# A change to a kernel

A Trainium2 kernel in raw Bass. Each change is traced through the code before it is run; then its result is given, and at the end why.

## The inputs

From the reference program:

~~~python
D_MODEL = 1024
BATCH = 1
SEQ = 512
DEPTH = 1
CHUNK = 64
D_MIX = D_MODEL
HEAD_DIM = 64
N_HEADS_A = 8
N_HEADS_B = 8
D_A = N_HEADS_A * HEAD_DIM
D_B = N_HEADS_B * HEAD_DIM
SG_BLOCK = 128
Q_BLOCK = 128
D_FF = 2816
CONV_W = 3
EPS = 1e-6
D_IN = 2 * D_A + 3 * D_B + N_HEADS_B
D_MIX_2 = D_MODEL
DN_WIDTH = D_MIX_2 // 2
DN_HEAD_K = 128
DN_HEAD_V = 128
DN_HEADS = DN_WIDTH // DN_HEAD_V
CONV_WIDTH = 4
DF_WIDTH = D_MIX_2 - DN_WIDTH
DF_HEAD_QK = 64
DF_HEAD_V = 2 * DF_HEAD_QK
DF_HEADS = DF_WIDTH // DF_HEAD_V
DN_QK = DN_HEADS * DN_HEAD_K
DN_V = DN_HEADS * DN_HEAD_V
DF_QK = DF_HEADS * 2 * DF_HEAD_QK
DF_V = DF_HEADS * DF_HEAD_V
COL_SIZES = (DN_QK, DN_QK, DN_V, DN_V, DN_HEADS, DN_HEADS, DF_QK, DF_QK, DF_V, DF_V)
IN_COLS = sum(COL_SIZES)
COL_OFFSETS = tuple(int(o) for o in np.cumsum(COL_SIZES)[:-1])
_drawn_inputs = setup_inputs
def setup_inputs(seed=0):
    out = dict(first_inputs(seed))
    for name, value in second_inputs(seed + 1).items():
        if name != "x":
            out[name + "_2"] = value
    return out
def setup_inputs(seed=0):
    import zlib
    import numpy as np
    out = dict(_drawn_inputs(seed))
    spreads = {}
    factors = {'norm_mix_g': 2.924,
     'sg_ln_g': 7.09,
     'norm_ffn_g': 4.031,
     'b_conv': 3.631,
     'dn_out_gain_2': 2.917,
     'q_gain_2': 7.882,
     'k_gain_2': 7.853,
     'lambda_q1_2': 6.177,
     'lambda_k1_2': 8.0,
     'df_out_gain_2': 3.71}
    for name, (base, spread) in spreads.items():
        noise = np.random.default_rng([zlib.crc32(name.encode()), seed]).standard_normal(out[name].shape)
        drawn = base * np.exp(spread * noise) if base else spread * noise
        out[name] = __import__('jax').numpy.asarray(drawn.astype(out[name].dtype))
    for name, factor in factors.items():
        out[name] = (out[name] * factor).astype(out[name].dtype)
    return out
~~~

## The kernel

This version passes the check below. Parts that the changes do not touch are left out, as marked.

~~~python
from contextlib import ExitStack
import numpy as np
import concourse.bass as bass
from concourse import mybir
F32 = mybir.dt.float32
F32R = mybir.dt.float32r
ALU = mybir.AluOpType
ACT = mybir.ActivationFunctionType
AX_X = mybir.AxisListType.X
P = 128
T = 512
D = 1024
KC = D // P
# ... lines 14 to 22 left out
U_VB = 0
# ... lines 24 to 36 left out
RING = 4
# ... lines 38 to 52 left out
C_GMIX, C_GFFN, C_GFIN, C_GN2 = (_cols(KC) for _ in range(4))
# ... lines 54 to 57 left out
C_FB, C_ALOG, C_DTB, C_DNG, C_QG, C_KG, C_DFG = (_cols(1) for _ in range(7))
C_LAM = _cols(4)
NPAR = _at
K_ID, K_ONE, K_HALF, K_CAUSAL, K_GNEG, K_LV = 0, 128, 256, 384, 896, 1024
# ... lines 62 to 73 left out
def _attention(heads, score="A", weigh="D", turn="B", attend="C", ahead=None):
    slots = []
    for n in range(NB * heads + 3):
        slot = []
        if 1 <= n <= NB * heads:
            slot.append((weigh, n - 1))
        if n < NB * heads:
            slot.append((score, n))
        if ahead and n % NB == 2 and n // NB + 1 < heads:
            slot.append((ahead, n // NB + 1))
        values = [(attend, (n - 6) // NB)] if n >= 6 and (n - 6) % NB == 0 else []
        turned = [(turn, n - 2)] if 2 <= n < NB * heads + 2 else []
        slots.append(slot + (values + turned if ahead else turned + values))
    return slots
def _flat(slots):
    return [x for slot in slots for x in slot]
# ... lines 90 to 138 left out
def _ring(order):
    out = []
    for what, n in order:
        if what == "kqv" and n:
            out.append(("ring", U_KQV + n + RING - 1))
        out.append((what, n))
        if what in ("qk", "u") and n[1] == 1:
            out.append(("ring", U_QK + MIX1_UNITS.index((what, n[0])) + RING - 1))
        elif what == "gate" and n == 2:
            out.append(("ring", U_WO + RING - 1))
        elif what == "wo" and n in (3, 5):
            out.append(("ring", U_WO + RING + n // 4))
        elif what == "ba":
            out.append(("ring", U_KQV + RING - 1))
        elif what == "dfv" and n % 2 == 1:
            out.append(("ring", U_DFV + n // 2 + RING - 1))
        elif what == "dfqk" and n[0] < 8 and n[1] == 1:
            out.append(("ring", U_DFQK + n[0] + RING - 1))
        elif what == "z" and n[1] == 1:
            out.append(("ring", U_Z + n[0] + RING - 1))
        elif what == "w2" and n == 0:
            out.append(("ring", U_WO2 + RING - 1))
# ... lines 161 to 173 left out
)
PCOL = [P * i * (i + 1) // 2 for i in range(NB)]
PALL = P * NB * (NB + 1) // 2
def build(nc, x_t, wstream, params, consts, sgw_t, sgb, out_t):
    with ExitStack() as ctx:
        here = [16512]
        def place(name, shape, dt, at=None):
            size = 4 * int(np.prod(shape[1:]))
            if at is None:
                at = here[0]
                here[0] += (size + 31) // 32 * 32
            return nc.alloc_sbuf_tensor_at(name, shape, dt, offset=at)
        def sem(name):
            return ctx.enter_context(nc.semaphore(name))
        X_AT = here[0]
        X = place("X", [P, KC, T], F32)
        GH = place("GH", [P, KC, T], F32R)
        GL = place("GL", [P, KC, T], F32R)
        RAW_AT = here[0]
        RAW = place("RAW", [P, RING, 1024], F32)
        LO = place("LO", [P, RING, 1024], F32R, RAW_AT)
# ... lines 195 to 201 stand in the diff
        KB = 1024
        MT = place("MT", [P, 8, T], F32, arena)
        KT1 = place("KT1", [P, 4, T], F32, arena + 16 * KB)
        VB = place("VB", [P, NB, 512], F32, arena + 24 * KB)
        P1 = place("P1", [P, 2, PALL], F32, arena + 32 * KB)
        PT1 = place("PT1", [P, NB, T], F32, arena + 42 * KB)
        NCB = place("NCB", [P, 2, T], F32, arena + 50 * KB)
        NCD = place("NCD", [P, 2, T], F32, arena + 54 * KB)
        FR = place("FR", [P, 3, T], F32, arena + 58 * KB)
        FRP = place("FRP", [P, 2, T], F32R, arena + 58 * KB)
        SGW = place("SGW", [P, 8, P], F32, arena + 64 * KB)
        SGB = place("SGB", [P, 4, P], F32, arena + 68 * KB)
        VA = place("VA", [P, NB, 512], F32, arena + 70 * KB)
        SQV = place("SQV", [P, NB, 512], F32, arena + 78 * KB)
        MH = place("MH", [P, KC, T], F32R, arena + 64 * KB)
        ML = place("ML", [P, KC, T], F32R, arena + 80 * KB)
        AH = place("AH", [P, NFF, T], F32R, arena)
        AL = place("AL", [P, NFF, T], F32R, arena + 44 * KB)
        AB = place("AB", [P, 2, T + 2], F32, arena + 88 * KB)
        YC = place("YC", [P, 2, T], F32, arena + 88 * KB + 4128)
        SQ = place("SQ", [P, 2, T], F32, arena + 96 * KB + 96)
# ... lines 223 to 260 left out
        PS = [ctx.enter_context(nc.psum_tensor(f"bank{b}", [P, 512], F32)) for b in range(8)]
        EPSC = SM[:, 0:4]
# ... lines 263 to 268 left out
        S1 = SM[:, 62:64]
# ... lines 270 to 276 left out
        IDENT, ONES, HALF = (CON[:, c:c + P] for c in (K_ID, K_ONE, K_HALF))
        CAUSAL = CON[:, K_CAUSAL:K_CAUSAL + 512]
        GNEG = CON[:, K_GNEG:K_GNEG + P]
        def level_mask(l):
            return CON[:, K_LV + P * l:K_LV + P * (l + 1)]
        def par(c, n=1, p0=0, p1=P):
            return PAR[p0:p1, c:c + n]
        def heads(ap):
            return ap.rearrange("p (h c) -> p h c", h=4)
        x_landed = [sem(f"x_landed{k}") for k in range(KC)]
        par_landed, con_landed, masks_landed = sem("par_landed"), sem("con_landed"), sem("masks_landed")
        sg_landed = sem("sg_landed")
        w_landed = [sem(f"w_landed{s}") for s in range(RING)]
        hi_landed = [sem(f"hi_landed{s}") for s in range(RING)]
        unit_split, unit_done = sem("unit_split"), sem("unit_done")
        stored, x_spilled = sem("stored"), sem("x_spilled")
        sq_made, sq_added, ss_made = sem("sq_made"), sem("sq_added"), sem("ss_made")
        sqb_made, sqb_added, gg_made = sem("sqb_made"), sem("sqb_added"), sem("gg_made")
        r1_root, r1_made, r1_mm, ms_made = sem("r1_root"), sem("r1_made"), sem("r1_mm"), sem("ms_made")
        mh_made, ml_made = sem("mh_made"), sem("ml_made")
        fh_made, fl_made = sem("fh_made"), sem("fl_made")
        rms_made, rcol_made, rb_mm, rb_ready = sem("rms_made"), sem("rcol_made"), sem("rb_mm"), sem("rb_ready")
# ... lines 299 to 305 stand in the diff
        sgw_masked = sem("sgw_masked")
        idr_made, negc_high, negc_split = sem("idr_made"), sem("negc_high"), sem("negc_split")
        g_high, g_split = sem("g_high"), sem("g_split")
        f_made, f_log, negc_ready = sem("f_made"), sem("f_log"), sem("negc_ready")
        gelu_made = sem("gelu_made")
        ncb_mm, ncb_made = sem("ncb_mm"), sem("ncb_made")
        s_made, max_made, exp_made, p_ready = (sem(n) for n in ("s_made", "max_made", "exp_made", "p_ready"))
        pt_mm, pt_freed, pv_made, attended = (sem(n) for n in ("pt_mm", "pt_freed", "pv_made", "attended"))
        gate_mm, gated = sem("gate_mm"), sem("gated")
        conv_started, conv_made = sem("conv_started"), sem("conv_made")
        silu_ff, ff_made, ah_made, al_made = (sem(n) for n in ("silu_ff", "ff_made", "ah_made", "al_made"))
        down_done, wo_done = sem("down_done"), sem("wo_done")
        lam_prod, lam_mm, lam_exp, lam_made = (sem(n) for n in ("lam_prod", "lam_mm", "lam_exp", "lam_made"))
        ba_v, ba_a = sem("ba_v"), sem("ba_a")
        cv_a, cv_v, cv_s = sem("cv_a"), sem("cv_v"), sem("cv_s")
        cols_mm, cols_made, gcb_mm, gcb_made = (sem(n) for n in ("cols_mm", "cols_made", "gcb_mm", "gcb_made"))
        dfv_freed = sem("dfv_freed")
        l2_sq, l2_mm, l2_rt, l2_rc, l2_bc, l2_made = (
            sem(n) for n in ("l2_sq", "l2_mm", "l2_rt", "l2_rc", "l2_bc", "l2_made"))
        qn_sq, qn_mm, qn_rt, qn_rc, qn_made = (sem(n) for n in ("qn_sq", "qn_mm", "qn_rt", "qn_rc", "qn_made"))
        tk_mm, tv_mm, g_mm, aq_mm = (sem(n) for n in ("tk_mm", "tv_mm", "g_mm", "aq_mm"))
        d_made, d_exp, eg_made, kd_made, vbt_made, nt_made, qe_made = (
            sem(n) for n in ("d_made", "d_exp", "eg_made", "kd_made", "vbt_made", "nt_made", "qe_made"))
        y_mm, ym_made, z_mm, xi_made, xt_mm, xt_made = (
            sem(n) for n in ("y_mm", "ym_made", "z_mm", "xi_made", "xt_mm", "xt_made"))
        u_mm, w_mm, uw_made = sem("u_mm"), sem("w_mm"), sem("uw_made")
        st_made, ws_mm, vn_made, ot_mm, kv_mm, od_made = (
            sem(n) for n in ("st_made", "ws_mm", "vn_made", "ot_mm", "kv_mm", "od_made"))
        ds_mm, dmax, dexp, dw_made = (sem(n) for n in ("ds_mm", "dmax", "dexp", "dw_made"))
        dpt_mm, dpt_freed, dpv_mm, dpv_freed = (sem(n) for n in ("dpt_mm", "dpt_freed", "dpv_mm", "dpv_freed"))
        silu_z = sem("silu_z")
        o_sq, o_mm, o_rt, o_rc, o_bc, o_made = (sem(n) for n in ("o_sq", "o_mm", "o_rt", "o_rc", "o_bc", "o_made"))
        def bank_of(g):
            return PS[g % 2]
        def up_bank(g):
            return PS[g % 4]
        def turn_of(what, n):
            return MIX1_UNITS.index((what, n))
        def out_bank(m):
            return PS[(G_WO2 % 2, 1 - G_WO2 % 2, 6, 7)[m % 4]]
        def out_tile(t):
            return (DQ, QT)[t // 4][:, t % 4, :]
        block = ctx.enter_context(nc.Block())
        @block.sync
# ... lines 350 to 362 stand in the diff
                    sp.dma_start(RAW[:, s, :],
                                 wstream[bass.ds(2 * i + s // 2, 1), :, 1024 * (s % 2):1024 * (s % 2 + 1)]
                                 .rearrange("o p n -> p (o n)")).then_inc(w_landed[s], 16)
            for m in range(KC):
                sp.wait_ge(gemm_freed, G_WO2 + m + 1)
                sp.dma_start(out_t[P * m:P * (m + 1), :], XR[:, m, :]).then_inc(stored, 16)
# ... lines 369 to 377 stand in the diff
                    pool.dma_start(HI[:, s, :],
                                   wstream[bass.ds(2 * i + s // 2, 1), :, 1024 * (s % 2):1024 * (s % 2 + 1)]
                                   .rearrange("o p n -> p (o n)")).then_inc(hi_landed[s], 16)
        @block.tensor
        def _(pe):
            def three(out, w, x, k, first, last, flip=False):
                (wh, wl), (xh, xl) = w, x
                for n, (a, b) in enumerate(((wh, xh), (wh, xl), (wl, xh))):
                    if flip:
                        a, b = b, a
                    mm = pe.matmul(out, a, b, start=(first and n == 0), stop=(last and n == 2))
                return mm
            def ring(u, blk, n=P):
# ... lines 391 to 397 stand in the diff
                    out = bank_of(g)
                for k in ks:
                    pe.wait_ge(made, m0 + k + 1)
                    mm = three(out[:, :], ring(u, k), (high[:, k, :], low[:, k, :]), k, k == 0, k == KC - 1)
                if k == KC - 1:
                    mm.then_inc(unit_done, 1)
            def product_out(m, ks):
                if m < 2:
                    pe.wait_ge(gemm_freed, G_WO2 + m - 1)
                elif m < 4:
                    pe.wait_ge(vn_made, 8)
                    pe.wait_ge(st_made, 9)
                else:
                    pe.wait_ge(gemm_freed, G_WO2 + m - 3)
                if ks[0] == 0:
                    product(U_WO2 + m, G_WO2 + m, fl_made, 0, FH, FL, range(4), out_bank(m))
                if ks[-1] == KC - 1:
                    product(U_WO2 + m, G_WO2 + m, gl_made, 3 * KC - 4, GH, GL, range(4, KC), out_bank(m))
# ... lines 416 to 422 stand in the diff
                            pe.wait_ge(*last_bank)
                        mm = three(PS[banks[b]][:, :], ring(u, k % 2, 512),
                                   (GH[:, k, P * b:P * (b + 1)], GL[:, k, P * b:P * (b + 1)]),
                                   k, k == 0, k == KC - 1, flip=True)
                    if k % 2 == 1:
                        mm.then_inc(unit_done, 1)
            def token_sums(out, src, groups=ONES[:, 0:1]):
                n = groups.shape[1]
                for b in range(NB):
                    mm = pe.matmul(out[:, n * b:n * (b + 1)], src[:, P * b:P * (b + 1)], groups, start=True, stop=True)
                return mm
            def over_rows(out, column):
                for b in range(NB):
                    mm = pe.matmul(out[:, P * b:P * (b + 1)], column(b), IDENT, start=True, stop=True)
                return mm
            def sum_squares(n):
                pe.wait_ge(sq_added, KC * (n + 1))
                token_sums(PS[7], ACC).then_inc(ss_made, 1)
# ... lines 441 to 448 stand in the diff
            spread_rms(0, PS[2])
            pe.wait_ge(va_freed, 2)
            product(U_F, G_F, gl_made, 0)
            def product_mixed(k):
                if k == 0:
# ... lines 454 to 460 stand in the diff
                               k == 0, k == KC - 1)
                    if k == KC - 1 and m < 3:
                        mm.then_inc(wo_done, 1)
                if k % 2 == 1:
                    mm.then_inc(unit_done, 1)
            def one_row(out, rows, h, parts):
                for n in range(2):
                    mm = pe.matmul(out[:, :], IDR[0:rows, h:h + 1].to_broadcast([rows, P]), parts[0:rows, n, :],
                                   start=(n == 0), stop=(n == 1))
                return mm
            def spread_decay(h):
                pe.wait_ge(negc_split, 1)
                if h >= 1:
                    pe.wait_ge(ncb_made, h)
                else:
                    pe.wait_ge(va_freed, 4)
                one_row(PS[7], 8, h, FRP).then_inc(ncb_mm, 1)
            def scores(n):
                h, i = n // NB, n % NB
                r = 64 * (h % 2)
                if i == 0:
# ... lines 482 to 487 left out
            def turn(n):
# ... lines 489 to 517 left out
            for what, n in MIX1_ORDER:
# ... lines 519 to 525 left out
                elif what == "B":
                    turn(n)
                elif what == "C":
                    attend(n)
                elif what == "gate":
                    gate(n)
                elif what == "wo":
                    product_mixed(n)
            pe.wait_ge(ncb_made, 8)
            pe.wait_ge(attended, 4)
            for m in range(4, KC):
                product(U_WO + m, G_WO + m, ml_made, 0, MH, ML, out=PS[m])
            def product_up(q, ks):
                pe.wait_ge(gemm_freed, G_WO + 4)
                product(U_UP + q, G_UP + q, gl_made, KC, ks=ks, out=up_bank(G_UP + q))
            product_up(0, range(KC - 1))
            product_up(1, range(2))
            sum_squares(1)
            product_up(1, range(2, KC - 1))
            spread_rms(1)
            product_up(0, (KC - 1,))
            product_up(1, (KC - 1,))
            for q in (2, 3):
                product_up(q, range(KC))
# ... lines 550 to 556 stand in the diff
                    mm.then_inc(unit_done, 1)
            for m in range(KC):
                pe.wait_ge(gemm_freed, G_DN + m - (1 if m else 3))
                for c in range(NFF):
# ... lines 561 to 567 stand in the diff
                               c == 0, c == NFF - 1)
                    if n % 8 == 7:
                        mm.then_inc(unit_done, 1)
                    elif c == NFF - 1:
                        mm.then_inc(down_done, 1)
            def lam():
                pe.wait_ge(lam_prod, 1)
                pe.matmul(PS[2][:, 0:2], ONES[0:64, :], LP[0:64, :], start=True, stop=True).then_inc(lam_mm, 1)
            def spread_row(h):
                one_row(PS[(2, 3, 7, 2)[h]], 4, h, RSP).then_inc(gcb_mm, 1)
            def rows_to_columns():
                pe.wait_ge(ba_a, 7)
                for b in range(NB):
                    mm = pe.transpose(PS[4][:, P * b:P * (b + 1)], RS[:, P * b:P * (b + 1)], IDENT)
                mm.then_inc(cols_mm, 1)
                pe.wait_ge(rb_ready, 3)
                pe.wait_ge(lam_exp, 1)
                pe.wait_ge(g_split, 1)
                for h in range(3):
                    spread_row(h)
            def head_sums(t):
# ... lines 589 to 602 left out
            def blk(b):
                return slice(P * b, P * (b + 1))
# ... lines 605 to 734 left out
            for what, n in MIX2_ORDER:
# ... lines 736 to 758 left out
                elif what == "dfv":
# ... lines 760 to 763 left out
                    product_tokens(U_DFV, (0, 1, 6, 7), 2 * KC, (n,))
# ... lines 765 to 792 left out
                elif what == "sb":
                    scan_output(n)
                elif what == "A":
                    df_scores(n)
                elif what == "B":
                    df_turn(n)
                elif what == "C":
                    df_attend(n)
                elif what == "z":
                    n, part = n
                    if n == 0:
                        pe.wait_ge(dexp, 32)
                    product(U_Z + n, G_Z + n, gl_made, 2 * KC, ks=range(2 * part, 2 * part + 2))
                elif what == "os":
                    out_sums(n)
                elif what == "og":
                    spread_out(n)
                elif what == "w2":
                    product_out(n, range(4))
            for m in range(KC):
                product_out(m, range(4 if m < 4 else 0, KC))
# ... lines 814 to 822 stand in the diff
                act.activation(SQ[:, 0, :], X[:, k, :], ACT.Square).then_inc(sq_made, 1)
            def root(n):
                act.wait_ge(ss_made, n + 1)
                act.activation(RCOL, PS[7][:, 0:NB], ACT.Sqrt, scale=1.0 / D, bias=EPSC[:, 0:1])\
                   .then_inc(rms_made, 1)
            def keep_rms(n, bank=PS[7]):
                act.wait_ge(rb_mm, n + 1)
                act.activation(RB[:, :], bank[:, :], ACT.Copy).then_inc(rb_ready, 1)
            def high(src, k, gain=None):
                act.activation(GH[:, k, :], src, ACT.Copy, scale=1.0 if gain is None else gain)\
                   .then_inc(gh_made, 1)
# ... lines 834 to 839 stand in the diff
            for e in range(2):
                act.dma_start(SGB[64 * e:64 * e + 64, :, :],
                              sgb[:, e, :].unsqueeze(0).to_broadcast([64, 4, P])).then_inc(sg_landed, 16)
            root(0)
            act.wait_ge(rcol_made, 1)
            act.wait_ge(unit_done, U_VB + 4)
            for b in range(NB):
                act.activation(VB[:, b, :], PS[2 + b][:, :], ACT.Copy, scale=RCOL[:, b:b + 1]).then_inc(vb_freed, 1)
            act.wait_ge(unit_done, U_VA + 4)
            for b, bank in enumerate((0, 1, 6, 7)):
                act.activation(VA[:, b, :], PS[bank][:, :], ACT.Gelu, scale=RCOL[:, b:b + 1]).then_inc(va_freed, 1)
                if b == 1:
                    keep_rms(0, PS[2])
            act.wait_ge(f_made, 1)
            act.activation(FR[0:8, 1, :], FR[0:8, 0, :], ACT.Abs).then_inc(f_log, 1)
            act.wait_ge(f_log, 1)
            act.activation(FR[0:8, 1, :], FR[0:8, 1, :], ACT.Exp, scale=-1.0).then_inc(f_log, 1)
            act.wait_ge(f_log, 2)
            act.activation(FR[0:8, 1, :], FR[0:8, 1, :], ACT.Ln, bias=EPSC[0:8, 3:4]).then_inc(f_log, 1)
            act.activation(IDR[:, :], IDENT[:, 0:8], ACT.Copy).then_inc(idr_made, 1)
            act.wait_ge(negc_ready, 1)
            act.activation(FRP[0:8, 0, :], FR[0:8, 2, :], ACT.Copy).then_inc(negc_high, 1)
            for what, h in MIX1_ORDER:
# ... lines 863 to 866 left out
                elif what == "ln" and n == (1, NB - 1):
                    act.wait_ge(ln_summed, NB)
                    act.activation(LNV, LNV, ACT.Sqrt, scale=1.0 / HD, bias=EPSC[:, 0:1]).then_inc(ln_root, 1)
                elif what == "K":
# ... lines 871 to 873 left out
                    act.activation(NCB[:, h % 2, :], PS[7][:, :], ACT.Copy).then_inc(ncb_made, 1)
# ... lines 875 to 883 left out
                elif what == "B":
# ... lines 885 to 888 left out
                    act.activation(PT1[:, 0:i + 1, P * i:P * (i + 1)],
                                   PS[4 + n % 2][:, 0:P * (i + 1)].rearrange("p (j c) -> p j c", c=P),
                                   ACT.Copy).then_inc(pt_freed, 1)
# ... lines 892 to 895 left out
                elif what == "split":
# ... lines 897 to 900 left out
                    act.activation(MH[:, h, :], MT[:, h, :], ACT.Copy).then_inc(mh_made, 1)
# ... lines 902 to 913 left out
            def high_value(t, tt):
                act.wait_ge(ff_made, t + 1)
                act.activation(AH[:, bass.ds(t, 1), :], PR[:, tt:tt + 1, :], ACT.Copy).then_inc(ah_made, 1)
# ... lines 917 to 939 left out
            act.activation(R1C, PS[7][:, 0:NB], ACT.Sqrt, scale=1.0 / D, bias=EPSC[:, 0:1]).then_inc(r1_root, 1)
            act.wait_ge(ms_made, 1)
            act.activation(RCOL, SS2C, ACT.Sqrt, scale=1.0 / D, bias=EPSC[:, 0:1]).then_inc(rms_made, 1)
            act.wait_ge(rb_mm, 3)
            act.activation(RB[:, :], PS[7][:, :], ACT.Copy).then_inc(rb_ready, 1)
            def rows(stage):
                if stage == 0:
# ... lines 947 to 952 left out
                    act.activation(R2[0:4, :], R2[0:4, :], ACT.Ln, bias=EPSC[0:4, 3:4]).then_inc(ba_a, 1)
                else:
# ... lines 955 to 959 left out
                    act.activation(RSP[0:4, 0, :], RS[0:4, :], ACT.Copy).then_inc(g_high, 1)
            def tile_of(t):
                return (KT, QT, VT)[t // 4][:, t % 4, :]
            for what, n in MIX2_ORDER:
# ... lines 964 to 968 left out
                elif what == "kqv":
                    act.wait_ge(gemm_freed, G_KQV + n + 1)
                    act.activation(tile_of(n), CB[:, n % 2, 3:T + 3], ACT.Copy,
# ... lines 972 to 979 left out
                elif what in ("cols", "cols3"):
                    for h in range(3) if what == "cols" else (3,):
                        act.wait_ge(gcb_mm, h + 1)
                        act.activation(EG[:, h, :], PS[(2, 3, 7, 2)[h]][:, :], ACT.Copy).then_inc(gcb_made, 1)
# ... lines 984 to 987 left out
                elif what == "dfv" and n == KC - 1:
                    act.wait_ge(rcol_made, 3)
                    act.wait_ge(unit_done, U_DFV + 4)
                    for b, bank in enumerate((0, 1, 6, 7)):
                        act.activation(DV[:, b, :], PS[bank][:, :], ACT.Copy, scale=RCOL[:, b:b + 1])\
                           .then_inc(dfv_freed, 1)
                elif what == "l2r":
                    act.wait_ge(l2_mm, 4 * n + 4)
                    act.activation(L2C[:, 4 * n:4 * n + 4, :],
                                   PS[5][:, 16 * n:16 * n + 16].rearrange("p (t b) -> p t b", b=NB), ACT.Sqrt,
                                   scale=1.0 if n == 0 else 128.0,
                                   bias=EPSC[:, 0:1] if n == 0 else EPSC[:, 1:2]).then_inc(l2_rt, 1)
                elif what == "dfqk":
# ... lines 1001 to 1011 left out
                    elif part == 2:
# ... lines 1013 to 1015 left out
                        act.activation(QNR[:, :], bank_of(G_DFQK + m)[:, :], ACT.Sqrt,
                                       scale=1.0 if m % 2 == 0 else 1.0 / HD,
                                       bias=EPSC[:, 2:3] if m % 2 == 0 else EPSC[:, 0:1]).then_inc(qn_rt, 1)
# ... lines 1019 to 1023 left out
                elif what == "X":
                    b, l = n
                    act.wait_ge(xt_mm, step(b, l) + 1)
                    act.activation(XT[:, b % 2, :, :], heads(PS[3 + 2 * (b % 2)][:, :]), ACT.Copy)\
                       .then_inc(xt_made, 1)
                elif what == "W":
                    act.wait_ge(u_mm, n + 1)
                    act.activation(VT[:, :, P * n:P * (n + 1)], heads(PS[2 + 2 * (n % 2)][:, :]), ACT.Copy)\
                       .then_inc(uw_made, 1)
                    act.wait_ge(w_mm, n + 1)
                    act.activation(KT[:, :, P * n:P * (n + 1)], heads(PS[3 + 2 * (n % 2)][:, :]), ACT.Copy)\
                       .then_inc(uw_made, 1)
                elif what == "sb" and n % 2 == 1:
                    act.wait_ge(ot_mm, n + 1)
                    act.activation(QT[:, :, CH * (n - 1):CH * (n + 1)], heads(PS[2][:, :]), ACT.Copy)\
# ... lines 1039 to 1051 left out
                elif what == "B":
# ... lines 1053 to 1056 left out
                    act.activation(PT2[:, 0:i + 1, P * i:P * (i + 1)],
                                   PS[6][:, 0:P * (i + 1)].rearrange("p (j c) -> p j c", c=P),
                                   ACT.Copy).then_inc(dpt_freed, 1)
                elif what == "C":
                    act.wait_ge(dpv_mm, n + 1)
                    act.activation(DQ[:, n, :], PS[7][:, :], ACT.Copy).then_inc(dpv_freed, 1)
# ... lines 1063 to 1075 left out
                elif what == "or":
                    tiles = slice(4 * n, 4 * n + 4)
                    act.wait_ge(o_mm, tiles.stop)
                    act.activation(OC[:, tiles, :], PS[5][:, NB * tiles.start:NB * tiles.stop]
                                   .rearrange("p (t b) -> p t b", b=NB), ACT.Sqrt,
                                   scale=1.0 / P, bias=EPSC[:, 0:1]).then_inc(o_rt, 1)
                elif what == "oh":
                    act.wait_ge(o_made, n + 1)
                    if n < 4:
                        act.wait_ge(dpv_mm, 4)
                        act.wait_ge(dw_made, 16)
                        act.activation(FH[:, n, :], out_tile(n), ACT.Copy).then_inc(fh_made, 1)
                    else:
                        act.wait_ge(unit_done, U_WO2)
                        high(out_tile(n), n)
                    act.dma_start(XR[:, n, :], out_t[P * n:P * (n + 1), :]).then_inc(x_landed[n], 16)
        @block.vector
        def _(dve):
            chain = [0]
            def then(ins):
                chain[0] += 1
                ins.then_inc(v_chain, 1)
                dve.wait_ge(v_chain, chain[0])
# ... lines 1099 to 1105 stand in the diff
                    dve.tensor_tensor(GL[:, k, :], src, GH[:, k, :].bitcast(F32), ALU.subtract).then_inc(gl_made, 1)
                else:
                    dve.scalar_tensor_tensor(GL[:, k, :], src, gain, GH[:, k, :].bitcast(F32),
                                             ALU.mult, ALU.subtract).then_inc(gl_made, 1)
            def add_square(n, k):
                dve.wait_ge(sq_made, KC * n + k + 1)
                if k == 0:
                    if n:
                        dve.wait_ge(ss_made, n)
                    dve.tensor_copy(ACC, SQ[:, 0, :]).then_inc(sq_added, 1)
                else:
                    dve.wait_ge(sq_added, KC * n + k)
                    dve.tensor_tensor(ACC, ACC, SQ[:, 0, :], ALU.add).then_inc(sq_added, 1)
            def invert_rms(n):
                dve.wait_ge(rms_made, n + 1)
                dve.reciprocal(RCOL, RCOL).then_inc(rcol_made, 1)
                dve.wait_ge(rb_ready, n + 1)
            def evacuate(g, unit, out, rows=P):
                dve.wait_ge(unit_done, unit + 1)
# ... lines 1125 to 1138 stand in the diff
            dve.wait_ge(rms_made, 1)
            dve.reciprocal(RCOL, RCOL).then_inc(rcol_made, 1)
            for u in range(U_F, U_F + 4):
                ring_low(u)
            dve.wait_ge(masks_landed, 16)
            dve.wait_ge(sg_landed, 48)
            dve.memset(SGW[64:128, :, 0:64], 0.0).then_inc(sgw_masked, 1)
            def over_group(col):
                return col.unsqueeze(2).to_broadcast([P, 8, HD])
            def layer_norm(stage, b):
                groups = VA[:, b, :].rearrange("p (h d) -> p h d", d=HD)
                mean, deviation = LNS[:, 8 * b:8 * b + 8], LNV[:, 8 * b:8 * b + 8]
                if stage == 0:
                    dve.wait_ge(va_freed, b + 1)
                    then(dve.tensor_reduce(mean, groups, AX_X, ALU.add))
                    then(dve.tensor_scalar(mean, mean, 1.0 / HD, None, ALU.mult))
                    dve.tensor_tensor(groups, groups, over_group(mean), ALU.subtract).then_inc(ln_centered, 1)
                elif stage == 1:
                    dve.wait_ge(ln_squared, b + 1)
                    dve.tensor_reduce(deviation, SQV[:, b, :].rearrange("p (h d) -> p h d", d=HD), AX_X, ALU.add)\
                       .then_inc(ln_summed, 1)
# ... lines 1160 to 1174 left out
            dve.tensor_tensor(FRP[0:8, 1, :], FR[0:8, 2, :], FRP[0:8, 0, :].bitcast(F32), ALU.subtract)\
# ... lines 1176 to 1195 left out
            for what, n in MIX1_ORDER:
                if what == "ring":
                    ring_low(n)
# ... lines 1199 to 1228 left out
                elif what == "split":
                    dve.wait_ge(mh_made, n + 1)
                    dve.tensor_tensor(ML[:, n, :], MT[:, n, :], MH[:, n, :].bitcast(F32), ALU.subtract)\
                       .then_inc(ml_made, 1)
            def add_mixed(m):
                if m < 3:
                    dve.wait_ge(wo_done, m + 1)
                else:
                    dve.wait_ge(unit_done, U_WO + m + 1)
                dve.tensor_tensor(X[:, m, :], X[:, m, :], PS[m][:, :], ALU.add).then_inc(gemm_freed, 1)
            for m in range(4):
                add_mixed(m)
            for m in range(KC):
                if m >= 4:
                    add_mixed(m)
                dve.wait_ge(gemm_freed, G_WO + m + 1)
                low(X[:, m, :], m, 1, par(C_GFFN + m))
                add_square(1, m)
                if m in (0, 2):
                    ring_low(U_WO + 6 + m // 2)
                elif 4 <= m < 7:
                    ring_low(U_UP + m - 4)
            invert_rms(1)
            then(dve.memset(AB[:, :, 0:2], 0.0))
            c0 = chain[0]
# ... lines 1254 to 1261 stand in the diff
                t = 2 * i + tt
                dve.wait_ge(unit_done, 2 * t + (U_UP + gv + 1))
                dve.tensor_tensor(AB[:, gv, 2:T + 2], up_bank(G_UP + 2 * tt + gv)[:, :], RB[:, :], ALU.mult)\
                   .then_inc(gemm_freed, 1)
            def convolved(i, tt, gv):
                t = 2 * i + tt
                dve.wait_ge(gemm_freed, 2 * t + (G_UP + gv + 1))
                dve.wait_ge(conv_started, 2 * t + (gv + 1))
                dve.scalar_tensor_tensor(YC[:, gv, :], AB[:, gv, 1:T + 1],
                                         PAR[:, bass.ds(6 * t + (C_FCW + 3 * gv + 1), 1)], YC[:, gv, :],
                                         ALU.mult, ALU.add).then_inc(v_chain, 1)
                dve.wait_ge(v_chain, 2 * t + (c0 + gv + 1))
                dve.scalar_tensor_tensor(YC[:, gv, :], AB[:, gv, 0:T],
                                         PAR[:, bass.ds(6 * t + (C_FCW + 3 * gv), 1)], YC[:, gv, :],
                                         ALU.mult, ALU.add).then_inc(conv_made, 1)
            def gated_value(i, tt):
                t = 2 * i + tt
                dve.wait_ge(silu_ff, t + 1)
                dve.wait_ge(conv_made, 2 * t + 2)
                dve.tensor_tensor(PR[:, tt, :], YC[:, 0, :], YC[:, 1, :], ALU.mult).then_inc(ff_made, 1)
            def low_value(t, tt):
                dve.wait_ge(ff_made, t + 1)
                dve.wait_ge(ah_made, t + 1)
                dve.tensor_tensor(AL[:, bass.ds(t, 1), :], PR[:, tt:tt + 1, :], AH[:, bass.ds(t, 1), :].bitcast(F32),
                                  ALU.subtract).then_inc(al_made, 1)
# ... lines 1287 to 1302 left out
            ring_low(U_DN + RING - 1)
            ring_low(U_DN + RING)
# ... lines 1305 to 1307 left out
            for m in range(KC):
                for u in range(U_DN + NFF * m // 8, U_DN + NFF * (m + 1) // 8):
                    if U_DN < u < U_BA - 1:
                        ring_low(u + RING)
# ... lines 1312 to 1325 left out
            ring_low(U_BA - 1 + RING)
# ... lines 1327 to 1335 left out
            def rows(stage):
# ... lines 1337 to 1339 left out
                else:
# ... lines 1341 to 1351 left out
                    dve.tensor_tensor(R1[0:4, :].rearrange("p (c n) -> p c n", n=CH),
                                      rows_by_chunk[:, :, CH - 1:CH].to_broadcast([4, T // CH, CH]),
                                      rows_by_chunk, ALU.subtract).then_inc(ba_v, 1)
# ... lines 1355 to 1358 left out
            def block_decays(b):
                dve.wait_ge(gcb_made, 4)
                dve.wait_ge(cols_made, 1)
                then(dve.tensor_tensor(AQK[:, b, :, :], EG[:, :, P * b:P * (b + 1)], over_head(COLS[:, b, 0, :]),
                                       ALU.subtract))
# ... lines 1364 to 1372 left out
            def block_inputs(b):
                s = b % 2
                A, B = (heads(PS[n + 2 * s][:, :]) for n in (2, 3))
                cols = slice(P * b, P * (b + 1))
# ... lines 1377 to 1383 left out
            def masked_y(b, l):
# ... lines 1385 to 1390 left out
                if l == 0:
                    dve.wait_ge(ym_made, step(b, l) + 1)
                    dve.tensor_tensor(XI[:, b % 2, :, :], IDENT.unsqueeze(1).to_broadcast([P, 4, P]),
                                      YM[:, b % 2, :, :], ALU.subtract).then_inc(xi_made, 1)
            def next_inverse(b, l):
                dve.wait_ge(z_mm, (b // 2) * 2 * (LEVELS - 1) + 2 * (l - 1) + b % 2 + 1)
                dve.wait_ge(xi_made, step(b, l - 1) + 1)
                dve.tensor_tensor(XI[:, b % 2, :, :], XI[:, b % 2, :, :], heads(PS[3 + 2 * (b % 2)][:, :]),
                                  ALU.subtract).then_inc(xi_made, 1)
# ... lines 1400 to 1410 left out
            def difference(n):
# ... lines 1412 to 1418 left out
                then(dve.tensor_scalar(S1[:, 0:1], rc[:, 1:2], NEGLAM, None, ALU.mult))
                dve.scalar_tensor_tensor(p, PB[:, 0:w], S1[:, 0:1], p, ALU.mult, ALU.add).then_inc(dw_made, 1)
            for what, n in MIX2_ORDER:
                if what == "ring":
                    ring_low(n)
                elif what == "scalars":
                    dve.wait_ge(g_high, 1)
                    dve.tensor_tensor(RSP[0:4, 1, :], RS[0:4, :], RSP[0:4, 0, :].bitcast(F32), ALU.subtract)\
                       .then_inc(g_split, 1)
                    dve.wait_ge(lam_exp, 1)
                    dve.scalar_tensor_tensor(NEGLAM, LE[:, 1:2], -LAMBDA_INIT, LE[:, 0:1],
                                             ALU.add, ALU.subtract).then_inc(lam_made, 1)
# ... lines 1431 to 1468 left out
                elif what == "dfqk":
                    n, part = n
                    if n >= 1 and part >= 2:
                        half = slice(256 * (part - 2), 256 * (part - 1))
                        dve.wait_ge(qn_rt, n)
                        dve.reciprocal(QNR[:, half], QNR[:, half]).then_inc(qn_rc, 1)
# ... lines 1475 to 1488 left out
                elif what == "sa":
# ... lines 1490 to 1493 left out
                    dve.tensor_tensor(new, new, heads(PS[6][r:r + 64, :]), ALU.subtract).then_inc(vn_made, 1)
# ... lines 1495 to 1513 left out
                elif what == "or":
                    tiles = slice(4 * n, 4 * n + 4)
# ... lines 1516 to 1525 left out
                elif what == "ol":
                    dve.wait_ge(o_made, n + 1)
                    if n < 4:
                        dve.wait_ge(fh_made, n + 1)
                        dve.tensor_tensor(FL[:, n, :], out_tile(n), FH[:, n, :].bitcast(F32), ALU.subtract)\
                           .then_inc(fl_made, 1)
                    else:
                        dve.wait_ge(gh_made, 3 * KC + n - 3)
                        dve.tensor_tensor(GL[:, n, :], out_tile(n), GH[:, n, :].bitcast(F32), ALU.subtract)\
                           .then_inc(gl_made, 1)
            for m in range(KC):
# ... lines 1537 to 1539 left out
                if m < KC - RING:
                    ring_low(U_WO2 + RING + m)
def _constants():
# ... lines 1543 to 1547 left out
    con[:, K_CAUSAL + 384:K_CAUSAL + 512] = np.where(i[None, :] <= i[:, None], 0.0, NEG)
# ... lines 1549 to 1559 left out
def _padded(parts):
    out = np.zeros((D, P), np.float32)
    for at, w in parts:
        out[:, at:at + w.shape[1]] = w
# ... lines 1564 to 1584 left out
def _parameters(i):
    p = np.zeros((P, NPAR), np.float32)
    def columns(at, v):
        v = v.reshape(-1, P).T
        p[:, at:at + v.shape[1]] = v
# ... lines 1590 to 1609 left out
def kernel(**inputs):
# ... lines 1611 to 1613 left out
    arrays = {
        "x_t": np.ascontiguousarray(i["x"][0].T),
        "wstream": _stream(i),
        "params": _parameters(i),
        "consts": _constants(),
# ... lines 1619 to 1627 left out
~~~

## The check

Each version is built for the chip and then run in the instruction-level simulator with its race detector on. The run must end, and the outputs must be finite and agree with the reference within bounds. A version can fail by a data race, a semaphore race, a deadlock, NaN or inf, wrong values, a read of memory that it has not written, or a refusal by the build. The simulator fills memory that was never written with NaN and refuses most reads of bytes that still belong to an earlier tile.

## Change 1, to the kernel above

~~~diff
--- before.py
+++ after.py
@@ -195,7 +195,9 @@
         HI = place("HI", [P, RING, 1024], F32R)
         CON = place("CON", [P, NCON], F32)
         PAR = place("PAR", [P, NPAR], F32)
+        RB_AT = here[0]
         RB = place("RB", [P, T], F32)
+        ZERO = place("ZERO", [P, T], F32R, RB_AT)
         SM = place("SM", [P, 320], F32)
         IDR = place("IDR", [P, 8], F32R)
         arena = here[0]
@@ -299,7 +301,8 @@
         gh_made, gl_made, x_updated = sem("gh_made"), sem("gl_made"), sem("x_updated")
         gemm_freed = sem("gemm_freed")
         v_chain = sem("v_chain")
-        eps_made = sem("eps_made")
+        eps_made, zero_made = sem("eps_made"), sem("zero_made")
+        first_high, first_half = sem("first_high"), sem("first_half")
         vb_freed, va_freed = sem("vb_freed"), sem("va_freed")
         ln_centered, ln_squared, ln_summed, ln_root, vn_ready = (
             sem(n) for n in ("ln_centered", "ln_squared", "ln_summed", "ln_root", "vn_ready"))
@@ -350,13 +353,17 @@
         def _(sp):
             def load_x(k):
                 sp.dma_start(X[:, k, :], x_t[P * k:P * (k + 1), :]).then_inc(x_landed[k], 16)
+            def load_half(u, half):
+                at = 1024 * (u % 2) + 512 * half
+                sp.dma_start(RAW[:, u, 512 * half:512 * (half + 1)], wstream[u // 2, :, at:at + 512])\
+                  .then_inc(w_landed[u], 16)
             load_x(0)
-            for u in range(RING):
-                sp.dma_start(RAW[:, u, :], wstream[u // 2, :, 1024 * (u % 2):1024 * (u % 2 + 1)])\
-                  .then_inc(w_landed[u], 16)
-                load_x(2 * u + 1)
-                if u < 3:
-                    load_x(2 * u + 2)
+            for k in range(KC):
+                load_half(k // 2, k % 2)
+                if k + 1 < KC:
+                    load_x(k + 1)
+                if k == 3:
+                    sp.dma_start(CON[:, 0:K_CAUSAL], consts[:, 0:K_CAUSAL]).then_inc(con_landed, 16)
             with sp.Fori(1, UNITS // 4) as i:
                 for s in range(RING):
                     sp.wait_ge(unit_done, 4 * i + (s - RING + 1))
@@ -369,9 +376,7 @@
             sp.wait_ge(stored, 16 * KC)
         @block.gpsimd
         def _(pool):
-            for u in range(RING):
-                pool.dma_start(HI[:, u, :], wstream[u // 2, :, 1024 * (u % 2):1024 * (u % 2 + 1)])\
-                    .then_inc(hi_landed[u], 16)
+            pool.memset(ZERO[:, :].bitcast(F32), 0.0).then_inc(zero_made, 1)
             with pool.Fori(1, UNITS // 4) as i:
                 for s in range(RING):
                     pool.wait_ge(unit_done, 4 * i + (s - RING + 1))
@@ -391,7 +396,7 @@
                 s = u % RING
                 return HI[:, s, n * blk:n * (blk + 1)], LO[:, s, n * blk:n * (blk + 1)]
             def product(u, g, made, m0, high=GH, low=GL, ks=range(KC), out=None):
-                pe.wait_ge(unit_split, u + 1)
+                pe.wait_ge(unit_split, u + 1 - RING)
                 if g >= 2 and out is None:
                     pe.wait_ge(gemm_freed, g - 1)
                 if out is None:
@@ -416,7 +421,10 @@
             def product_tokens(u0, banks, m0, kks=range(KC), last_bank=None):
                 for k in kks:
                     u = u0 + k // 2
-                    pe.wait_ge(unit_split, u + 1)
+                    if u < RING:
+                        pe.wait_ge(first_half, k + 1)
+                    else:
+                        pe.wait_ge(unit_split, u + 1 - RING)
                     pe.wait_ge(gl_made, m0 + k + 1)
                     for b in range(NB):
                         if last_bank and k == 0 and b == NB - 1:
@@ -441,8 +449,11 @@
             def spread_rms(n, bank=PS[7]):
                 pe.wait_ge(rcol_made, n + 1)
                 over_rows(bank, lambda b: RCOL[:, b:b + 1].to_broadcast([P, P])).then_inc(rb_mm, 1)
+            pe.wait_ge(zero_made, 1)
+            for _ in range(12):
+                pe.matmul(PS[6][:, :], ZERO[:, 0:P], ZERO[:, :], start=True, stop=True)
+            product_tokens(U_VB, (2, 3, 4, 5), 0)
             pe.wait_ge(con_landed, 16)
-            product_tokens(U_VB, (2, 3, 4, 5), 0)
             sum_squares(0)
             product_tokens(U_VA, (0, 1, 6, 7), 0, last_bank=(rms_made, 1))
             pe.wait_ge(vb_freed, 1)
@@ -454,7 +465,7 @@
                     pe.wait_ge(gated, 4)
                     pe.wait_ge(exp_made, 32)
                 u = U_WO + k // 2
-                pe.wait_ge(unit_split, u + 1)
+                pe.wait_ge(unit_split, u + 1 - RING)
                 pe.wait_ge(ml_made, k + 1)
                 for m in range(4):
                     mm = three(PS[m][:, :], ring(u, 4 * (k % 2) + m), (MH[:, k, :], ML[:, k, :]), k,
@@ -550,7 +561,7 @@
             with pe.Fori(1, NFF // 2) as i:
                 for q in range(4):
                     u, g = U_UP + q, G_UP + q
-                    pe.wait_ge(unit_split, 4 * i + (u + 1))
+                    pe.wait_ge(unit_split, 4 * i + (u + 1 - RING))
                     pe.wait_ge(gemm_freed, 4 * i + (g - 3))
                     for k in range(KC):
                         mm = three(up_bank(g)[:, :], ring(u, k), (GH[:, k, :], GL[:, k, :]), k, k == 0, k == KC - 1)
@@ -561,7 +572,7 @@
                     n = NFF * m + c
                     u = U_DN + n // 8
                     if n % 8 == 0:
-                        pe.wait_ge(unit_split, u + 1)
+                        pe.wait_ge(unit_split, u + 1 - RING)
                     if m == 0:
                         pe.wait_ge(al_made, c + 1)
                     mm = three(bank_of(G_DN + m)[:, :], ring(u, n % 8), (AH[:, c, :], AL[:, c, :]), c,
@@ -814,9 +825,9 @@
         @block.scalar
         def _(act):
             act.dma_start(PAR[:, :], params).then_inc(par_landed, 16)
-            act.dma_start(CON[:, 0:K_CAUSAL], consts[:, 0:K_CAUSAL]).then_inc(con_landed, 16)
+            act.wait_ge(eps_made, 4)
+            act.activation(S1, EPSC[:, 0:2], ACT.Copy)
             act.wait_ge(par_landed, 16)
-            act.wait_ge(eps_made, 4)
             def square_tile(n, k):
                 if KC * n + k >= 1:
                     act.wait_ge(sq_added, KC * n + k)
@@ -834,6 +845,9 @@
             for k in range(KC):
                 act.wait_ge(x_landed[k], 16)
                 high(X[:, k, :], k, par(C_GMIX + k))
+                half = slice(512 * (k % 2), 512 * (k % 2 + 1))
+                act.wait_ge(w_landed[k // 2], 16 * (k % 2 + 1))
+                act.activation(HI[:, k // 2, half], RAW[:, k // 2, half], ACT.Copy).then_inc(first_high, 1)
                 square_tile(0, k)
             act.dma_start(CON[:, K_CAUSAL:NCON], consts[:, K_CAUSAL:NCON]).then_inc(masks_landed, 16)
             act.dma_start(SGW[:, :, :], sgw_t).then_inc(sg_landed, 16)
@@ -1099,7 +1113,6 @@
             for c, v in enumerate((EPS, 128 * EPS, 64 * EPS, 1.0)):
                 dve.memset(EPSC[:, c:c + 1], v).then_inc(eps_made, 1)
             dve.wait_ge(par_landed, 16)
-            dve.wait_ge(con_landed, 16)
             def low(src, k, n, gain=None):
                 dve.wait_ge(gh_made, KC * n + k + 1)
                 if gain is None:
@@ -1125,14 +1138,17 @@
                 dve.tensor_tensor(out, bank_of(g)[0:rows, :], RB[0:rows, :], ALU.mult).then_inc(gemm_freed, 1)
                 dve.wait_ge(gemm_freed, g + 1)
             def ring_low(u):
-                dve.wait_ge(hi_landed[u % RING], 16 * (u // RING + 1))
-                dve.wait_ge(w_landed[u % RING], 16 * (u // RING + 1))
+                dve.wait_ge(hi_landed[u % RING], 16 * (u // RING))
+                dve.wait_ge(w_landed[u % RING], 16 * (u // RING + 2))
                 dve.tensor_tensor(LO[:, u % RING, :], RAW[:, u % RING, :], HI[:, u % RING, :].bitcast(F32),
                                   ALU.subtract).then_inc(unit_split, 1)
             for k in range(KC):
                 low(X[:, k, :], k, 0, par(C_GMIX + k))
-                if k % 2 == 0:
-                    ring_low(k // 2)
+                half = slice(512 * (k % 2), 512 * (k % 2 + 1))
+                dve.wait_ge(first_high, k + 1)
+                rest = dve.tensor_tensor(LO[:, k // 2, half], RAW[:, k // 2, half], HI[:, k // 2, half].bitcast(F32),
+                                         ALU.subtract)
+                rest.then_inc(first_half, 1)
                 add_square(0, k)
             for u in range(U_VA, U_VA + 4):
                 ring_low(u)
@@ -1254,8 +1270,8 @@
             def low_next(i, tt, gv):
                 slot = (U_UP + 2 * tt + gv + RING - 1) % RING
                 turn = (U_UP + 2 * tt + gv + RING - 1) // RING
-                dve.wait_ge(hi_landed[slot], 16 * i + 16 * (turn + 1))
-                dve.wait_ge(w_landed[slot], 16 * i + 16 * (turn + 1))
+                dve.wait_ge(hi_landed[slot], 16 * i + 16 * turn)
+                dve.wait_ge(w_landed[slot], 16 * i + 16 * (turn + 2))
                 dve.tensor_tensor(LO[:, slot, :], RAW[:, slot, :], HI[:, slot, :].bitcast(F32),
                                   ALU.subtract).then_inc(unit_split, 1)
             def scaled(i, tt, gv):
~~~

### Trace

1. The diff, in order.
   - Allocation: `ZERO` (F32R, [P, T]) is placed at `RB_AT`, over `RB`.
   - Semaphores: `zero_made`, `first_high` and `first_half` are added.
   - SP: the four first weight loads become eight half loads, each `.then_inc(w_landed[u], 16)`. `CON[:, 0:K_CAUSAL]` is loaded here after k == 3.
   - Pool: the first four `HI` loads go, and a memset of `ZERO` comes in.
   - PE: `unit_split` thresholds drop by RING; units below RING wait on `first_half`; 12 matmuls of `ZERO` go into `PS[6]`; the `con_landed` wait moves below the VB product.
   - ACT: the CON load goes, an early Copy into `S1` comes in, and HI halves are made from RAW.
   - DVE: the `con_landed` wait goes, the first units are split by halves, and `ring_low` and `low_next` get new thresholds.

2. Does `ZERO` collide with `RB`? `ZERO` and `RB` both take 2048 bytes per partition at `RB_AT`, so `SM` stays where it was. Pool writes `ZERO` and PE waits for `zero_made`. The first printed write of `RB` is `keep_rms(0, PS[2])`, behind `rb_mm >= 1`. That increment comes from a PE matmul issued after the 12 dummies, and the Trainium skill's TensorE page has matmuls start and complete in program order. The overwrite therefore follows the last read.

3. Do the dummies disturb `PS[6]`? Their output is 512 fp32, one bank, with `start=True, stop=True`. Nothing printed reads bank 6 before the VA product, whose k == 0 matmul has `first` true and starts afresh. ACT reads that bank only after `unit_done` reaches `U_VA + 4`. The operands are F32R in SBUF, written through an F32 bitcast with zero bits; the skill does not say whether a builder refuses that producer, so nothing rests on it.

4. Do the `unit_split` counts still match? `U_VB = 0`, so units 0 to 3 no longer increment it. The first printed increment after them is `ring_low(U_VA)`. With U_VA as the next unit, 4, the count becomes 1, and PE waits for 4 + 1 - 4 = 1. For unit 7 the value is 4 on both sides. The loop threshold `4 * i + (u + 1 - RING)` shifts by the same four. `product`, `product_mixed` and the down product shift too. These agree.

5. Do the ring semaphores agree after the first turn? Each `w_landed[s]` ends the first turn at 32. The SP loop at i = 1 takes it to 48, and `ring_low(4)` waits for 16 * (1 + 2) = 48. `hi_landed[s]` starts its first increment at i = 1 and reaches 16, and the wait is 16 * 1. At turn 10 the values are 192 and 160 on both sides. `low_next` has 16*i + 16*(turn + 2) and 16*i + 16*turn, the same counts.

6. Are the reused ring bytes safe? SP waits `unit_done >= 4 * i + (s - RING + 1)`, so slot 0 at i = 1 waits for 1. PE increments that after k = 1 of unit 0, having waited `first_half >= 2`. DVE gave that after `first_high >= 2`, which covers ACT's reads of RAW and writes of HI. LO shares RAW's bytes, and DVE overwrites a half only after ACT has read it. Reload and Pool's HI reload both stand behind these accesses.

7. Can the opening deadlock? At k = 0 ACT makes `GH`, then HI half 0, then the square. DVE makes `GL`, waits `first_high >= 1`, splits, then adds the square. At k = 1 ACT's square waits `sq_added >= 1`, which DVE gives in trip 0. At k = 7 the wait is for 7, given in trip 6. PE at k waits `first_half >= k + 1` and `gl_made >= k + 1`, both from trip k. No cycle appears.

8. Does the moved CON load leave a read uncovered? PE waits `con_landed` before `ONES` is read in `sum_squares(0)`. ACT reads `IDENT` for `IDR` after `unit_done` reached `U_VA + 4`, a PE increment past that wait. The printed DVE use of `IDENT` is in `masked_y`, much later and behind PE results. The new ACT Copy into `S1` reads `EPSC` after `eps_made >= 4`, and its two columns are next written by DVE in `difference`, far behind ACT signals.

9. Is the half load known to be present when ACT reads it? SP issues `load_half(0, 0)`, `load_x(1)`, `load_half(0, 1)` with no wait between them. Both half loads increment `w_landed[0]` by 16. ACT then does `act.wait_ge(w_landed[k // 2], 16 * (k % 2 + 1))`.
   - For k = 0 the threshold is 16, with two DMAs in flight whose total is 32.
   - For k = 1 it is 32, which only the pair together can meet.
   - For k = 6 it is 16 on `w_landed[3]`, again with `load_half(3, 0)` and `load_half(3, 1)` both issued.

10. Could the SP queue's order close that? The two come from one issuing engine, but the skill's DMA page says completion is not FIFO per issuing engine. The increment counts up to 16 SDMA engines that finish independently. It names this very case: with two DMAs in flight on one semaphore, a wait for the first DMA's 16 can pass on the second's early increments. For example 12 engines done with half 0 plus 4 done with half 1 make 16, with part of half 0 missing. `x_landed[k]` belongs to other loads, and no wait in SP stands between the halves.

11. Does another wait cover it indirectly? Before reading half 0, ACT waits only `x_landed[0]` and this threshold. `high` reads X, not RAW. DVE has no `w_landed` wait of its own in the first turn and relies on `first_high`. Hence nothing orders `load_half(0, 0)` ahead of the Copy from `RAW[:, 0, 0:512]` except a count that the other half can fill. By contrast the old first turn used one load and one threshold per slot, and the loop's reloads are separated by `unit_done`. The sums on `sg_landed` (48) and `stored` (16 * KC) wait for the full total, so they lack this ambiguity.

12. Ranking. The counts, aliases, banks and opening order hold in the printed lines. The weak place is the 16 threshold on each `w_landed` for even k, met first at k = 0: different increments can satisfy it. The underlying read of RAW is thereby also not ordered with its DMA, but the cause is the shared semaphore, and the detector should meet it as a semaphore race. Wrong data or NaN would need an unlucky completion order. A pass remains possible if the detector treats loads on one queue as ordered. The forecast is a semaphore race on `w_landed`.

Verdict before the run: it fails with a semaphore race (chance of passing: 20 in 100).

### Result

The version failed with a semaphore race.

~~~text
SemaphoreRace: Activation (I-5028) waits for semaphore $112 w_landed0 >= 16, which can be met by SP (I-118) (incremented it to 16) and also by SP (I-120) (incremented it to 32): on hardware the wait may pass after either.
~~~

## Trying a fix

Steps 9 to 12 found this fault: I-5028 is ACT's `w_landed0 >= 16` at k = 0, and I-118 and I-120 are the loads of slot 0's two halves. The repair must wait for the pair's total, 32, also on slots 1 to 3; that keeps every later count.

~~~diff
--- before.py
+++ after.py
@@ -847,5 +847,5 @@
                 high(X[:, k, :], k, par(C_GMIX + k))
                 half = slice(512 * (k % 2), 512 * (k % 2 + 1))
-                act.wait_ge(w_landed[k // 2], 16 * (k % 2 + 1))
+                act.wait_ge(w_landed[k // 2], 32)
                 act.activation(HI[:, k // 2, half], RAW[:, k // 2, half], ACT.Copy).then_inc(first_high, 1)
                 square_tile(0, k)
~~~

Only both half loads together reach 32, and the reload to 48 follows `unit_done`, hence `first_high` and this wait. SP issues both halves without waiting, so no cycle arises. Half-sized splitting stays; the even half now also awaits its partner. No semaphore is added and `ring_low` keeps its counts. What remains is a race hidden behind the first message, perhaps around left-out lines that relied on removed waits. A pass is likely. Chance of passing: 86 in 100.

The patched version passed the check.

The pass confirms that waiting for both halves' total removes the race; the patched version was not run on a chip. It cures the fault, with more order than needed: an even half could be copied once its own load lands, but now waits for its partner's too. The sentence "The repair must wait for the pair's total" is therefore too strong: a semaphore of its own for each half would also remove the ambiguity. The half loads, the `HI` copies and the half-sized splits stay. The one edited line serves all four slots, and no other printed wait needs mending.

## Why change 1 failed

An increment that a `>=` wait does not count is safe if it is ordered after the wait, or after the increments that the wait counted. The second half's was ordered after neither. The Trainium skill's DMA page adds that the engines of one DMA finish independently, so on a chip ACT could read parts of RAW not yet landed (not run). Before the change each slot's first turn had one load on `w_landed[u]`, so 16 could only mean that load.

The trace in hindsight. Steps 9 and 10 decided it. Step 11 rightly found no covering wait, though its "ACT waits only `x_landed[0]` and this threshold" is false: ACT has also waited for `eps_made` and `par_landed`, neither of which concerns RAW.

Step 8 has a detail that the printed lines do not show: "its two columns are next written by DVE in `difference`". The printed line there writes only `S1[:, 0:1]`, one column, and other lines of `difference` are left out.

Step 4 took U_VA as 4 from lines left out. Step 3's doubt whether a builder refuses `ZERO` as an F32R operand is settled by the results: the check builds a version before it runs it, the first one got as far as a semaphore race, and the patched version passed.

To carry over. When one load is split into two DMAs that increment the same semaphore, check each intermediate threshold: an intermediate count by itself does not show that a given part has landed, unless the second DMA is issued only after the intermediate wait has passed or after the first DMA's full increment has arrived. A separate semaphore for each part also avoids the ambiguity.
